# A change to a kernel

A Trainium2 kernel in Tile. Each change is traced through the code before it is run; then its result is given, and at the end why.

## The inputs

From the reference program:

~~~python
D_MODEL = 1024
BATCH = 1
SEQ = 512
DEPTH = 2
MLA_HEADS = 8
MLA_NOPE = 64
MLA_ROPE = 32
MLA_V = 64
MLA_Q_RANK = 256
MLA_KV_RANK = 128
ROPE_BASE = 10000.0
Q_BLOCK = 128
POS_MAX_OFFSET = 4096
MLSTM_HEADS = 4
MLSTM_DH = 64
MLSTM_CHUNK = 64
M_INIT = -1e30
SSD_HEADS = 4
SSD_HEADDIM = 64
SSD_GROUPS = 2
SSD_HPG = SSD_HEADS // SSD_GROUPS
SSD_STATE = 128
SSD_CONV = 5
SSD_CHUNK = 128
MLA_OUT = MLA_HEADS * MLA_V
MLSTM_W = MLSTM_HEADS * MLSTM_DH
SSD_INNER = SSD_HEADS * SSD_HEADDIM
MIX_WIDTH = MLA_OUT + MLSTM_W + SSD_INNER
SSD_CONV_DIM = SSD_INNER + 2 * SSD_GROUPS * SSD_STATE
IN_SIZES = (MLA_Q_RANK, MLA_KV_RANK, MLA_ROPE,
            MLSTM_W, MLSTM_W, MLSTM_W, MLSTM_W, 4 * MLSTM_HEADS,
            SSD_INNER, SSD_CONV_DIM, 2 * SSD_HEADS)
IN_WIDTH = sum(IN_SIZES)
N_GROUPS = 4
EXPERTS_PER_GROUP = 4
N_EXPERTS = N_GROUPS * EXPERTS_PER_GROUP
TOP_K = 2
D_EXPERT = 256
DEEPNORM_ALPHA = (2 * DEPTH) ** 0.25
DEEPNORM_BETA = (8 * DEPTH) ** -0.25
def setup_inputs(seed=0):
    out = dict(first_inputs(seed))
    for name, value in second_inputs(seed + 1).items():
        if name != "x":
            out[name + "_2"] = value
    return out
def setup_inputs(seed=0):
    import zlib
    import numpy as np
    out = dict(_drawn_inputs(seed))
    spreads = {}
    factors = {'mla_q_norm': 8.0,
     'mla_kv_norm': 8.0,
     'mlstm_norm': 8.0,
     'ssd_conv_b': 5.749,
     'ssd_d': 8.0,
     'ssd_norm': 6.686,
     'router_group_b': 7.279,
     'router_expert_b': 8.0,
     'norm_mix_w_2': 3.586,
     'gdn_norm_w_2': 17.921,
     'lru_conv_b_2': 8.977,
     'lru_gate_a_b_2': 198.424,
     'lru_gate_x_b_2': 53.082,
     'norm_mlp_w_2': 11.393,
     'final_norm_w_2': 22.054}
    for name, (base, spread) in spreads.items():
        noise = np.random.default_rng([zlib.crc32(name.encode()), seed]).standard_normal(out[name].shape)
        drawn = base * np.exp(spread * noise) if base else spread * noise
        out[name] = __import__('jax').numpy.asarray(drawn.astype(out[name].dtype))
    for name, factor in factors.items():
        out[name] = (out[name] * factor).astype(out[name].dtype)
    return out
~~~

## The kernel

This version passes the check below. Parts that the changes do not touch are left out, as marked.

~~~python
import math
from contextlib import ExitStack, contextmanager
import concourse.bass as bass
import concourse.tile as tile
from concourse import mybir
F32 = mybir.dt.float32
FR = mybir.dt.float32r
BF = mybir.dt.bfloat16
I32 = mybir.dt.int32
AF = mybir.ActivationFunctionType
OP = mybir.AluOpType
AX = mybir.AxisListType
P = 128
S = 512
NT = S // P
D = 1024
KD = D // P
NEG = -1e30
TCKW = dict(schedule_with_timeline_sim=True)
from itertools import chain as chain_
# ... lines 21 to 35 left out
    def rearrange(self, *a, **k):
        return HL(self.h.rearrange(*a, **k), self.l.rearrange(*a, **k))
# ... lines 38 to 47 left out
class Kernel:
    def __init__(self, tc, a, out, dbg=None, stage=None):
# ... lines 50 to 55 left out
        self.gate = []
# ... lines 57 to 65 left out
    def t(pool, tag, shape, dt=F32, bufs=None):
        kw = {} if bufs is None else {"bufs": bufs}
        return pool.tile(list(shape), dt, name=tag, tag=tag, **kw)
    def hl(self, pool, tag, shape, bufs=None):
        return HL(self.t(pool, tag + "h", shape, FR, bufs), self.t(pool, tag + "l", shape, FR, bufs))
    def ps(self, kind, shape, dt=F32):
        pool = self.banks[kind]
        n = 1
        for s in shape[1:]:
            n *= s
        full = pool.tile([P, 512], dt, name=kind, tag=kind)
        v = full[:shape[0], :n]
        if len(shape) == 3:
            v = v.rearrange("p (a b) -> p a b", b=shape[2])
        elif len(shape) == 4:
            v = v.rearrange("p (a b c) -> p a b c", b=shape[2], c=shape[3])
        return v
    PSUM = {"mix": dict(tr=1, dc=2, sm=3), "att": dict(tr=1, sc=2, pt=2, po=1),
            "moe": dict(tr=2, pg=1, py=1, ht=1, sm=1), "hyb": dict(tr=1, dc=1, sm=4), "mlp": dict(tr=2, dn=3)}
    def psum_for(self, phase):
        self.psx.close()
        for kind, n in self.PSUM[phase].items():
# ... lines 88 to 96 left out
    def split(self, dst, src, heng="act", leng="dve"):
        nc = self.nc
        if heng == "act":
            nc.scalar.copy(dst.h, src)
        elif heng == "pool":
            nc.gpsimd.tensor_scalar(dst.h, src, 1.0, None, op0=OP.mult)
        else:
            nc.vector.tensor_copy(dst.h, src)
        (nc.gpsimd if leng == "pool" else nc.vector).tensor_tensor(dst.l, src, dst.h, op=OP.subtract)
    def split_cols(self, perm, dst, src, heng, leng):
        if perm is None:
            return self.split(dst, src, heng, leng)
        d, s = (x.rearrange("p (g c) -> p g c", c=c) for x, c in ((dst, perm[0]), (src, perm[1])))
        for to, at, n in perm[2]:
# ... lines 111 to 127 stand in the diff
        h = self.t(pool, tag + "_h", [P, n], F32)
        y = self.t(pool, tag + "_y", [P, n], F32)
        v.tensor_scalar(h, x, 0.5 * scale, 0.5 * eps, op0=OP.mult, op1=OP.add)
        v.tensor_scalar(y.bitcast(I32), h.bitcast(I32), -0.5, 1597463007.0 - 2.0 ** 22 - 2.0 ** 31, op0=OP.mult, op1=OP.add)
        for it in range(3):
            to = out if it == 2 else y
            if n == 1:
# ... lines 135 to 151 left out
    def pump(self):
        while self.tasks:
# ... lines 154 to 161 left out
            self.loaded.append(t)
    def load(self, t, rings):
# ... lines 164 to 166 left out
        rings = list(rings)
        for r in rings:
            r.live += 1
        with self.tc.high_priority(self.ahead):
            for k0 in range(0, t.kt, 2 * per):
# ... lines 172 to 175 left out
                g = self.gate.pop(0) if self.gate else None
# ... lines 177 to 181 left out
                for src, at in t.segs:
                    n = src.shape[1]
                    s = src if t.kp else src[k0 * P:(k0 + m) * P]
                    s = s.rearrange("(p k) n -> p k n", p=P) if t.kp else s.rearrange("(k p) n -> p k n", p=P)
                    self.nc.sync.dma_start(rv[:, :, at:at + n], s)
# ... lines 187 to 208 left out
    def _consts(self, tmp):
# ... lines 210 to 213 left out
        self.ident = mk("ident", OP.is_equal)
# ... lines 215 to 222 left out
    def rope_tables(self):
# ... lines 224 to 226 left out
        with ExitStack() as x:
            w = self.pool(x, "rope", side="right")
            pi = self.t(w, "pi", [NT, P], I32)
            nc.sync.dma_start(pi, self.a["positions"].rearrange("b (t p) -> (b t) p", p=P))
            pf4 = self.t(w, "pf4", [NT, P])
            nc.vector.tensor_copy(pf4, pi)
            pp = self.ps("tr", [P, NT])
            nc.tensor.transpose(pp, pf4, self.ident[:NT, :NT])
# ... lines 235 to 237 left out
            for i, f in enumerate(INV_FREQ):
# ... lines 239 to 244 left out
            import numpy as np
            c1 = float(np.float32(6.28125))
            r = 2 * math.pi - c1
            c2 = float(np.float32(np.round(r * 2 ** 20) / 2 ** 20))
            c3 = float(np.float32(r - c2))
# ... lines 250 to 272 left out
            pt = self.ps("tr", [P, NT, P])
            for i in range(NT):
                nc.tensor.transpose(pt[:, i, :], tk[:, i, :], self.ident)
            self.ropeT = self.t(c, "ropeT", [P, S])
            nc.scalar.copy(self.ropeT, pt.rearrange("p t q -> p (t q)"))
    def to_T(self, dst, src, i, gc=None, bc=None, pool=None, rs=None):
        nc = self.nc
        for g in range(KD // 4):
            p = self.ps("tr", [P, 4, P])
            for j in range(4):
                f = 4 * g + j
                if rs is None:
                    nc.tensor.transpose(p[:, j, :], src[:, f * P:(f + 1) * P], self.ident)
                else:
                    nc.tensor.matmul(p[:, j, :], src[:, f * P:(f + 1) * P], rs, start=True, stop=True)
            d = dst[:, 4 * g:4 * g + 4, i * P:(i + 1) * P]
            if gc is None:
# ... lines 290 to 292 left out
            for j in range(4):
                f = 4 * g + j
                if bc is None:
                    nc.scalar.activation(d.h[:, j], p[:, j], AF.Copy, scale=gc[:, f:f + 1])
                    nc.vector.scalar_tensor_tensor(d.l[:, j], p[:, j], gc[:, f:f + 1], d.h[:, j], op0=OP.mult,
                                                   op1=OP.subtract)
                elif f in (3, 6, 7):
                    nc.scalar.activation(y[:, j], p[:, j], AF.Identity, scale=gc[:, f:f + 1], bias=bc[:, f:f + 1])
                else:
                    nc.vector.tensor_scalar(y[:, j], p[:, j], gc[:, f:f + 1], bc[:, f:f + 1], op0=OP.mult, op1=OP.add)
# ... lines 303 to 307 left out
    def tok_steps(self, xT, key, ncols, evac, kd=KD, ks=None, step=KD):
        w = self.take(key)
        ks = ks or list(range(kd))
# ... lines 311 to 335 left out
    def log1pexp(self, pool, tag, x, shape):
        nc, v = self.nc, self.nc.vector
        T = lambda s: self.t(pool, tag + s, shape)
        ab, z, z2, acc = T("a"), T("z"), T("s"), T("c")
        v.scalar_tensor_tensor(ab, x, -1.0, x, op0=OP.mult, op1=OP.max)
        nc.scalar.activation(ab, ab, AF.Exp, scale=-1.0)
# ... lines 342 to 351 left out
    def decay(self, pool, tag, mask, negrow, col, bufs=2):
        nc = self.nc
        p = self.ps("dc", [P, 4, P])
        for h in range(4):
            nc.tensor.transpose(p[:, h, :], negrow[:, h:h + 1].to_broadcast([P, P]), self.ident)
        w = self.t(pool, tag, [P, 4, P], bufs=bufs)
        nc.vector.tensor_tensor(w, mask[:, None, :].to_broadcast([P, 4, P]), p, op=OP.subtract)
        for h in range(4):
            nc.scalar.activation(w[:, h, :], w[:, h, :], AF.Exp, bias=col[:, h:h + 1])
        return w
    def moments(self, pool, r, sums, jk, eps, eng=None):
        nc, v = self.nc, self.nc.vector
        T = lambda tag: self.t(pool, tag, [P, 1], bufs=2)
        nm, ss, rs = T("lnnm"), T("lnss"), T("lnrs")
        if sums.shape[1] > 1:
            sm = T("lnsm")
# ... lines 368 to 370 left out
        nc.scalar.activation(jk, r, AF.Square, bias=nm, accum_out=ss)
# ... lines 372 to 378 left out
    def mixer_layer(self, l):
# ... lines 380 to 392 left out
        pr = self.par
        al, dtb = pr["al"], pr["dtb"]
        gbv = pr["gb"].rearrange("p (d k h) -> p d k h", d=2, k=2)
# ... lines 396 to 434 left out
        with ExitStack() as y:
            at = self.pool(y, f"att{l}")
# ... lines 437 to 460 left out
    def ssd_conv(self, l, m, XT):
        nc, a = self.nc, self.a
        cw = self.par["cw"]
# ... lines 464 to 482 left out
                pt = self.ps("tr", [P, 4, P])
# ... lines 484 to 488 left out
    def ssd_scan(self, l, m, mm_, Z):
# ... lines 490 to 492 left out
        dsk, gn = self.par["dsk"], self.par["sgn"]
# ... lines 494 to 567 left out
            pt = self.ps("tr", [P, 4, P])
# ... lines 569 to 571 left out
    def mlstm_gates(self, m, IG, Bc, Bt):
        nc, v = self.nc, self.nc.vector
        U = self.t(m, "U", [P, 2, 16])
# ... lines 575 to 581 left out
        dg = self.t(m, "dg", [32, 32])
# ... lines 583 to 623 left out
                pt = self.ps("tr", [P, 4, P])
# ... lines 625 to 632 left out
    def mlstm(self, l, m, XT):
# ... lines 634 to 658 left out
        for c in range(NT):
            if c == AT:
                self.proj_tok(XT, (l, "o"), 256, lambda i, p: nc.scalar.activation(To[:, i, :], p, AF.Tanh, scale=0.5))
# ... lines 662 to 714 left out
    def mla_in(self, l, m, tmp, XT):
        nc, a, v = self.nc, self.a, self.nc.vector
        gcol = self.par["gcol"]
# ... lines 718 to 725 left out
        pq = self.ps("tr", [P, 2, NT])
        ms = self.t(m, "ms", [P, 2, NT])
        for n, fs in enumerate(((0, 1), (2,))):
# ... lines 729 to 736 left out
        for n, fs in enumerate(((0, 1), (2,))):
            pr = self.ps("tr", [P, NT, P])
            for i in range(NT):
                nc.tensor.transpose(pr[:, i, :], rs[:, n, i:i + 1].to_broadcast([P, P]), self.ident)
            for f in fs:
                c = C[f]
                v.tensor_tensor(c, c, pr.rearrange("p t q -> p (t q)"), op=OP.mult)
                nc.scalar.activation(cT.h[:, f, :], c, AF.Copy, scale=gcol[:, f:f + 1])
                v.scalar_tensor_tensor(cT.l[:, f, :], c, gcol[:, f:f + 1], cT.h[:, f, :], op0=OP.mult, op1=OP.subtract)
    def rope_keys(self, m, KR):
# ... lines 747 to 756 left out
        pt = self.ps("tr", [P, NT, P])
        for i in range(NT):
            nc.tensor.transpose(pt[:, i, :], kr[:, i].rearrange("p j e -> p (j e)"), self.ident)
        self.KT = [self.hl(m, f"KT{j}", [P, 2, S]) for j in range(2)]
        src = pt[64:128].rearrange("p t q -> p (t q)")
        for K in self.KT:
            for e in range(2):
                self.split(HL(K.h[64:128, e], K.l[64:128, e]), src)
    def mla(self, l, m, yb, yc):
        nc, v = self.nc, self.nc.vector
        cT, KT = self.cT, self.KT
        scale = 96 ** -0.5
# ... lines 769 to 778 left out
        def keys(j):
            wk = W[j // 2][1]
            for e in range(2):
                at = (2 * j + e) % 4 * P
                p = self.ps("mm", [64, S])
                self.mm(p, wk[:, at:at + 64], cT[:, 2, :])
                self.split(HL(KT[j % 2].h[0:64, e], KT[j % 2].l[0:64, e]), p)
        def query(h):
            wq = W[h // 4][0]
            p = self.ps("mm", [P, S])
            at = h % 4 * P
            for k in range(2):
                self.mm(p, wq[k][:, at:at + P], cT[:, k, :], start=k == 0, stop=k == 1)
# ... lines 792 to 798 left out
        def scores(h, i):
# ... lines 800 to 803 left out
            v.tensor_scalar(mx, mx, -scale, None, op0=OP.mult)
            hd[h, i] = self.t(m, "pr", [P, S], bufs=2)
            nc.scalar.activation(hd[h, i], p, AF.Exp, bias=mx, scale=scale)
        def turn(h, i):
            pr = hd[h, i]
            pt = self.ps("pt", [P, 4, P])
            for k in range(4):
                nc.tensor.transpose(pt[:, k, :], pr[:, k * P:(k + 1) * P], self.ident)
# ... lines 812 to 836 left out
        for u in range(32 + 3):
            h, i = divmod(u, 4)
# ... lines 839 to 846 left out
            if 2 <= u < 34:
                turn(*divmod(u - 2, 4))
            if u >= 3:
                values(*divmod(u - 3, 4))
# ... lines 851 to 875 left out
    def moe_consts(self):
# ... lines 877 to 883 left out
        with ExitStack() as x:
# ... lines 885 to 895 left out
            nc.gpsimd.iota(tk[:, :, 0], pattern=[[0, NT]], base=0, channel_multiplier=1,
                           allow_small_or_imprecise_dtypes=True)
            nc.gpsimd.iota(tk[:, :, 1], pattern=[[P, NT]], base=0, channel_multiplier=0,
                           allow_small_or_imprecise_dtypes=True)
            nc.vector.tensor_copy(self.tokc, tk)
            self.tokp = self.t(c, "tokp", [P, 1])
# ... lines 902 to 921 stand in the diff
        rb = self.t(pool, "eth", [P, 256], bufs=2)[:, 0:KD * 20].rearrange("p (k n) -> p k n", n=20)
        pm = self.ps("ht", [P, 2, 20])
        for n, w in ((1, rb), (0, rw)):
            nc.vector.tensor_tensor(w, rw, gc[:, n * KD:(n + 1) * KD][:, :, None].to_broadcast([P, KD, 20]), op=OP.mult)
            s = self.t(pool, f"rs{n}", [P, 20])
            nc.vector.tensor_reduce(s, w.rearrange("p k n -> p n k"), axis=AX.X, op=OP.add)
            nc.tensor.matmul(pm[:, n], self.ones, s, start=True, stop=True)
        nc.vector.scalar_tensor_tensor(rw, pm[:, 0][:, None, :].to_broadcast([P, KD, 20]), -1.0 / D, rw,
                                       op0=OP.mult, op1=OP.add)
        nc.vector.tensor_tensor(bias, bias, pm[:, 1], op=OP.add)
    def expert(self, pool, parts, idx, store, n=CAP):
        nc, v = self.nc, self.nc.vector
        G = self.t(pool, "G", [P, D], bufs=4)
        self.rows.append(G)
# ... lines 936 to 939 left out
        for g in range(2):
            p = self.ps("tr", [P, 4, n])
            for j in range(4):
                nc.tensor.transpose(p[:, j, :], G[:n, 4 * g + j:D:KD], self.ident[:n, :n])
# ... lines 944 to 948 left out
            with parts[q] as w:
                for k in range(KD):
                    self.mm(pg[:, q * 256:(q + 1) * 256], GT[:, k, :], w[k], start=k == 0, stop=k == KD - 1)
        th = self.t(pool, "eth", [P, 256], bufs=2)[:n]
        nc.scalar.activation(th, pg[:, 0:256], AF.Tanh, scale=0.5)
        v.scalar_tensor_tensor(th, th, 1.0, pg[:, 0:256], op0=OP.add, op1=OP.mult)
# ... lines 955 to 960 stand in the diff
        hT = self.hl(pool, "hT", [P, 2, P], bufs=2)[:, :, 0:n]
        self.split(hT, pt)
        yield
        Y = self.t(pool, "Ye", [P, D], bufs=2)[:n]
        with parts[2] as w:
            for z in range(2):
# ... lines 967 to 994 left out
    def part_now(self, src, kt, ncols, raw, ring):
        raws, self.raws = self.raws, [raw]
        t = Task(None, None, [(src, 0)], kt, ncols, True)
# ... lines 998 to 1002 left out
    def route(self, pool, LG):
        nc, v = self.nc, self.nc.vector
        T = lambda tag, shape, dt=F32: self.t(pool, tag, shape, dt)
        G = 4 * NT
        b4 = lambda ap: ap[:, :, None].to_broadcast([P, ap.shape[1], 4])
        def top(tag, x):
            n = x.shape[1]
            t = T(tag + "t", [P, n, 4])
            m, mm = T(tag + "x", [P, n]), T(tag + "m", [P, n])
# ... lines 1012 to 1017 left out
        el = T("el", [P, G, 4])
        v.tensor_copy(el.rearrange("p (t g) e -> p t g e", g=4), LG[:, :, 4:20].rearrange("p t (g e) -> p t g e", e=4))
        m1, o1 = top("o1", el)
        e2 = T("e2", [P, G, 4])
# ... lines 1022 to 1025 left out
        ge = T("ge", [P, NT, 4])
        v.tensor_tensor(ge, gl, b4(gm), op=OP.subtract)
        nc.scalar.activation(ge, ge, AF.Exp)
        gp = T("gp", [P, NT])
        v.tensor_reduce(gp, ge, axis=AX.X, op=OP.add)
        v.reciprocal(gp, gp)
        w1, w2 = T("w1", [P, NT]), T("w2", [P, NT])
# ... lines 1033 to 1041 left out
        M = [T("M1", [P, NT, 16]), T("M2", [P, NT, 16])]
# ... lines 1043 to 1045 left out
        Mb = T("Mb", [P, NT, 16], BF)
# ... lines 1047 to 1054 left out
        PM = T("PM", [P, 16, NT + 2])
        q = T("q", [P, NT, 16])
        v.scalar_tensor_tensor(PM[:, :, 0:NT], pp[:, 0:NT].rearrange("p t e -> p e t"), 1.0,
                               Mb.rearrange("p t e -> p e t"), op0=OP.add, op1=OP.mult)
        PS = T("PS", [P, NT, 16])
        v.tensor_copy(PS, pp[:, 0:NT])
        ct = T("ct", [P, 16])
        v.tensor_copy(ct, pp[:, NT, :])
        cnt = T("cnt", [P, 1], I32)
        with nc.allow_low_precision("counts up to 512"):
            v.tensor_reduce(cnt, ct, axis=AX.X, op=OP.max)
        ov, oc = T("ov", [P, 16]), T("oc", [P, 16])
# ... lines 1067 to 1078 left out
        rows = []
        for n, m_ in enumerate(M):
            v.tensor_tensor(m_, m_, PS, op=OP.mult)
            r = T(f"row{n}", [P, NT], I32)
            with nc.allow_low_precision("whole numbers below 4096"):
                v.tensor_reduce(r, m_, axis=AX.X, op=OP.add)
            rows.append(r)
        return (w1, w2), rows, PM, cnt
    def overflow(self, l, pool, PM, raw, ring):
        nc, tc, a, v = self.nc, self.tc, self.a, self.nc.vector
        nc.sync.dma_start(self.PMd.rearrange("e p t -> p e t"), PM, allow_slow_non_contiguous=True)
        wg = a["expert_w_gate"][l].rearrange("e d f -> (e d) f")
        wu = a["expert_w_up"][l].rearrange("e d f -> (e d) f")
        wd = a["expert_w_down"][l].rearrange("e f d -> (e f) d")
# ... lines 1093 to 1119 left out
    def level_masks(self, room):
# ... lines 1121 to 1123 left out
        exact = dict(allow_small_or_imprecise_dtypes=True)
        j = room[:, 4, 0:1].bitcast(I32)
        nc.gpsimd.iota(j, pattern=[[0, 1]], base=0, channel_multiplier=1)
        ji, jf = room[:, 4, 8:13].bitcast(I32), room[:, 4, 16:21]
# ... lines 1128 to 1130 left out
        for n in range(5):
            b = 1 << n
            f, o = room[:, n % 2, 0:32], room[:, 2 + n % 2, 0:32]
# ... lines 1134 to 1140 left out
    def rms(self, pool, out, x, g, eps=1e-6, jk=None, eng=None):
# ... lines 1142 to 1150 left out
        if g is None:
            nc.scalar.activation(out, x, AF.Copy, scale=rs)
# ... lines 1153 to 1167 left out
    def hybrid(self, R, load_R, finish):
# ... lines 1169 to 1176 left out
        room = [R[:, j // 2, j % 2 * S:j % 2 * S + S] for j in range(6)]
        room, other = room[:4], room[4:]
# ... lines 1179 to 1181 left out
        dtb, al = self.par["dtb"][:, 0:4], self.par["al"][:, 0:4]
        def evac_z(q):
            def f(i, p):
                n = 256
                tz = self.t(me, "tz", [P, 256])[:, :n]
                nc.scalar.activation(tz, p[:, :n], AF.Tanh, scale=0.5)
                v.scalar_tensor_tensor(Z[:, i, n * q:n * q + n], tz, 1.0, p[:, :n], op0=OP.add, op1=OP.mult)
                if q:
                    v.tensor_copy(BA[:, 0, i, :], p[:, 256:260])
                    v.tensor_tensor(BA[:, 1, i, :], p[:, 260:264], dtb, op=OP.add)
# ... lines 1192 to 1194 left out
        cw = self.par["cw"]
# ... lines 1196 to 1200 left out
        def evac_qkv(f, p):
            ac = self.conv4(m, p, lambda k: cw[:, 12 * k + f:12 * k + f + 1], None)
            th = other[f % 2]
            nc.scalar.activation(th, ac, AF.Tanh)
            kind, h = divmod(f, 4)
            dst = (qT[:, h, :], kT[:, h, :], ac)[kind]
            v.scalar_tensor_tensor(dst, th, 1.0, ac, op0=OP.add, op1=OP.mult)
            pt = self.ps("tr", [P, 4, P])
            for c in range(NT):
                nc.tensor.transpose(pt[:, c, :], dst[:, c * P:(c + 1) * P], self.ident)
# ... lines 1211 to 1217 left out
        for n, nm in enumerate(("lru_gate_a_w_2", "lru_gate_x_w_2")):
# ... lines 1219 to 1221 left out
        lc = self.par["lc"]
        v.tensor_scalar(lc[:, 20:28], lc[:, 20:28], 0.5, None, op0=OP.mult)
        ap = lc[:, 28:32]
# ... lines 1225 to 1230 left out
        def evac_x(f, p):
            xr = self.conv4(m, p, lambda k: lc[:, 4 * k + f:4 * k + f + 1], lc[:, 16 + f:17 + f])
            tt = [other[f % 2], room[f]]
            for n in range(2):
                pg = self.ps("tr", [P, S])
# ... lines 1236 to 1256 left out
        nc.scalar.activation(LO, LO, AF.Sqrt, scale=-1.0)
# ... lines 1258 to 1315 left out
        def prep(c):
# ... lines 1317 to 1345 left out
            for n in range(1, 5):
                T = T1_(f"T32{c}")
# ... lines 1348 to 1363 left out
            T = T1_(f"T32{c}")
# ... lines 1365 to 1380 left out
            T = X64
# ... lines 1382 to 1393 left out
        def chain(c):
            cs, hs = slice(c * P, (c + 1) * P), slice(4 * c, 4 * c + 4)
            col = lambda x, h: x[:, 4 * c + h:4 * c + h + 1]
            QK, XTr = ready.pop(c)
            O = h4(vtm[:, c, :])
# ... lines 1399 to 1401 left out
            T, U = O, T2("U")
            if c > 0:
# ... lines 1404 to 1406 left out
                T = T2("T")
# ... lines 1408 to 1428 left out
            if c > 0:
                for h in range(4):
                    v.scalar_tensor_tensor(O[:, h], pa[:, h], col(rq, h), O[:, h], op0=OP.mult, op1=OP.add)
# ... lines 1432 to 1447 left out
        def evac_g(f, p):
            x2, w = (other, room[0:2], room[2:4])[f % 3]
# ... lines 1450 to 1452 left out
            nc.scalar.activation(w, w, AF.Tanh, scale=math.sqrt(2.0 / math.pi))
            v.scalar_tensor_tensor(w, w, 1.0, p, op0=OP.add, op1=OP.mult)
            v.scalar_tensor_tensor(LO[:, f, :], w, 0.5, LO[:, f, :], op0=OP.mult, op1=OP.mult)
        def others():
            yield from self.tok_steps(XT, ("z", 0), 256, evac_z(0), step=4)
            gn = self.par["sgn"][:, 0:P]
# ... lines 1459 to 1462 left out
        def chunk(c):
            yield from prep(c)
            while c > 0 and now[0] < there.get(c - 1, now[0] + 1):
# ... lines 1466 to 1476 left out
        def feed(c):
            pt = self.ps(("tr", "dc")[c % 2], [P, 4, P])
            for f in range(4):
                nc.tensor.transpose(pt[:, f, :], Z[:, c, f * P:(f + 1) * P], self.ident)
            self.split(mix[0][:, 0:4, c * P:(c + 1) * P], pt)
        def out_steps():
            mix.append(self.new_act())
# ... lines 1484 to 1488 left out
            for i in range(NT):
                while now[0] < fed.get(i, now[0] + 1):
# ... lines 1491 to 1508 left out
        with self.tc.manual_schedule(engines={mybir.EngineType.PE}):
            gs = {c: chunk(c) for c in range(NT)}
            due = {c: 0.0 for c in range(NT)}
            small = 0.0
            while gs:
                if small >= SMALL and between() is None:
                    small = 0.0
                for c in sorted(gs):
# ... lines 1517 to 1526 left out
                    if r[0]:
                        small = small + r[0] if r[0] < 0.8 else 0.0
                    break
                else:
                    if between() is None:
                        small = 0.0
# ... lines 1533 to 1570 left out
    def second(self):
        nc, a, v = self.nc, self.a, self.nc.vector
        with ExitStack() as c:
            rp = self.pool(c, "res2")
            R = self.t(rp, "R", [P, NT, D])
# ... lines 1576 to 1585 left out
            self.bcast_load(g, a["norm_mlp_w_2"][0], D)
            g2 = self.t(rp, "lg2", [P, D])
            self.bcast_load(g2, a["final_norm_w_2"], D)
# ... lines 1589 to 1607 left out
    def plan(self):
        a, T = self.a, []
        add = lambda *z, **k: T.append(Task(*z, **k))
        for l in range(2 if self.stage != "second" else 0):
            w = a["w_in"][l]
            col = lambda at, n: [(w[:, at:at + n], 0)]
            add((l, "C"), "m", [(w[:, 1440:1712], 0), (w[:, 2480:2488], 272), (w[:, 384:416], 280)], KD, 312)
            for j in range(3):
                add((l, "cv", j), "m", col(1712 + 256 * j, 256), KD, 256)
            for j in range(2):
                add((l, "a", j), "m", col(256 * j, 256 - 128 * j), KD, 256 - 128 * j)
            for j in range(2):
                add((l, "qk", j), "m", col(416 + 256 * j, 256), KD, 256)
            add((l, "v"), "m", col(928, 256), KD, 256)
            add((l, "o"), "m", col(1184, 256), KD, 256)
            for h in range(2):
                add((l, "uq", h), "m", [(a["mla_w_uq"][l][:, h * 384:(h + 1) * 384], 0)], 2, 512,
                    perm=(128, 96, [(0, 0, 96), (96, 80, 16), (112, 64, 16)]))
                add((l, "ukv", h), "m", [(a["mla_w_ukv"][l][:, h * 512:(h + 1) * 512], 0)], 1, 512)
            for q in range(4):
                add((l, "out", q), "m" if q < 2 else "x", [(a["w_out"][l][:, q * 256:(q + 1) * 256], 0)], KD, 256)
            for e in range(17):
                if e < 16:
                    add((l, "g", e), "x", [(a["expert_w_gate"][l, e], 0)], KD, 256, kp=True)
                    add((l, "u", e), "x", [(a["expert_w_up"][l, e], 0)], KD, 256, kp=True)
                if e > 0:
                    add((l, "d", e - 1), "x", [(a["expert_w_down"][l, e - 1], 0)], 2, D, kp=True)
        w = a["w_in_2"][0]
# ... lines 1636 to 1638 left out
        for n, at in (("lx", 2056), ("lg", 2568)):
            for j in range(2):
                add((n, j), "m", [(w[:, at + 256 * j:at + 256 * j + 256], 0)], KD, 256)
            if n == "lx":
                add(("z", 0), "m", [(w[:, 1536:1792], 0)], KD, 256)
        for q in range(4):
            add(("out2", q), "m", [(a["w_out_2"][0][:, q * 256:(q + 1) * 256], 0)], KD, 256)
        w1, w2 = a["w_ff1_2"][0], a["w_ff2_2"][0]
# ... lines 1647 to 1654 left out
        return T
    def run(self):
        nc, a = self.nc, self.a
        with ExitStack() as ctx:
            self.cpool = self.pool(ctx, "const")
            self.ppool = self.pool(ctx, "par")
# ... lines 1661 to 1671 left out
            with ExitStack() as c2:
                xp = self.pool(c2, "x0", bufs=4, side="right")
                xt = []
                with self.tc.high_priority():
                    for i in range(NT):
                        xt.append(self.t(xp, "xt", [P, D]))
# ... lines 1678 to 1681 left out
                if self.stage == "second":
                    g = self.t(xp, "lg", [P, D], bufs=1)
                    self.bcast_load(g, a["norm_mix_w_2"][0], D)
                for i in range(NT):
                    src = xt[i]
                    if self.stage == "second":
                        nc.sync.dma_start(self.X2d[i * P:(i + 1) * P, :], src)
                        src = self.t(xp, "nrm", [P, D], bufs=2)
                        self.rms(xp, src, xt[i], g)
# ... lines 1691 to 1700 stand in the diff
                    self.moe_consts()
                    for l in range(2):
                        self.layer(l)
# ... lines 1704 to 1736 stand in the diff
        self.new_act = lambda: self.hl(pool, "actT", [P, KD, S])
        return self.new_act()
    def layer(self, l):
        nc, tc, a, v = self.nc, self.tc, self.a, self.nc.vector
        mixT = self.mixer_layer(l)
        self.ctx.close()
        tok = lambda i: slice(i * P, (i + 1) * P)
        with ExitStack() as c:
            mo = self.pool(c, f"moe{l}")
            R = self.t(mo, "R", [P, NT, D])
            src = a["x"][0] if l == 0 else self.X2d
            for i in range(NT):
                nc.sync.dma_start(R[:, i], src[tok(i), :])
            if l:
                gb = [self.t(mo, "Ye", [P, D], bufs=2) for _ in range(2)]
                for t, n in zip(gb, ("ln2_g", "ln2_b")):
                    self.bcast_load(t, a[n][l - 1], D)
                for i in (1, 0, 2, 3):
                    e = nc.gpsimd if i % 2 else v
                    e.tensor_tensor(R[:, i], R[:, i], gb[0], op=OP.mult)
                    e.tensor_tensor(R[:, i], R[:, i], gb[1], op=OP.add)
            halves = lambda: self.t(mo, "raw", [P, 2 * UNIT]).rearrange("p (z d) -> p z d", z=2)
            gb = halves()
            gb = [gb[:, z] for z in range(2)]
            for t, n in zip(gb, ("ln1_g", "ln1_b")):
                self.bcast_load(t, a[n][l], D)
            self.psum_for("moe")
            rw, bias, gc = self.router_weights(l, mo)
# ... lines 1765 to 1769 left out
            sums = self.t(mo, "sums", [P, NT, 4])
            LG = self.t(mo, "LG", [P, NT, 20])
            def fin(i, q, p):
                r = R[:, i, q * 256:(q + 1) * 256]
                v.scalar_tensor_tensor(r, r, 2 ** 0.5, p, op0=OP.mult, op1=OP.add, accum_out=sums[:, i, q:q + 1])
                if q == 1 and i == 0:
                    self.router_fold(mo, rw, bias, gc)
                if q < 3:
                    return
                xt = self.t(mo, "Ye", [P, D], bufs=2)
                for g in range(2):
                    p = self.ps("tr", [P, 4 * P])
                    for j in range(4):
                        f = 4 * g + j
                        nc.tensor.transpose(p[:, j * P:(j + 1) * P], R[:, i, f * P:(f + 1) * P], self.ident)
                    (nc.vector.tensor_copy if g else nc.scalar.copy)(xt[:, g * 512:(g + 1) * 512], p)
                r = R[:, i]
                nm, rs = self.moments(mo, r, sums[:, i], self.t(mo, "G", [P, D], bufs=4), 1e-5)
                u = self.t(mo, "G", [P, D], bufs=4)
                v.scalar_tensor_tensor(u, r, nm, gb[0], op0=OP.add, op1=OP.mult)
                for k in range(KD):
                    nc.tensor.matmul(pl[:, i, :], xt[:, k * P:(k + 1) * P], rw[:, k], start=k == 0, stop=k == KD - 1)
                v.scalar_tensor_tensor(LG[:, i], pl[:, i], rs, bias, op0=OP.mult, op1=OP.add)
                v.scalar_tensor_tensor(r, u, rs, gb[1], op0=OP.mult, op1=OP.add)
# ... lines 1794 to 1797 left out
            x2 = ExitStack()
            raw2 = Ring(self.pool(x2, f"yraw{l}", bufs=4, side="right"), 4)
            self.rows = rows_in = []
            ord_ = [self.raw0, raw1] + [raw2] * 4 + [self.raw0, raw1]
            self.gate = [{'N': None, 'R': R[:, 3]}.get(z) if z in 'NR' else (lambda e=int(z): rows_in[e]) for z in 'NNNNRR1122']
            self.set_phase("x", ord_ + [Ring(mo, 1)], [self.ring0] * 4 + [ring1] * 2, [("act", "pool")])
# ... lines 1804 to 1826 stand in the diff
                    next(ex[s])
                for z in (1, 2, 3):
                    if s - z in ex:
                        next(ex[s - z])
            if l == 1:
                gb = halves()
# ... lines 1833 to 1838 stand in the diff
            ring2 = Ring(self.pool(x2, f"oring{l}", bufs=4, side="right"), 4)
            with tc.If(n > CAP):
                self.overflow(l, mo, PM, raw1, ring2)
            x2.close()
            x1.close()
            XT = self.open_act()
            Yg = [self.t(mo, tag, [P, D], bufs=n) for tag, n in [("GTl", 2)] * 2 + [("G", 4)] * 4 + [("GTh", 2)] * 2 * l]
# ... lines 1846 to 1849 left out
            for i in range(NT):
                for j in range(2):
                    nc.gpsimd.indirect_dma_start(out=Yg[i][j], out_offset=None, in_=self.Yd,
                                                 in_offset=bass.IndirectOffsetOnAxis(ap=rows[j][:, i:i + 1], axis=0))
            self.gate = [Yg[3][0]] * 2
            for i in range(NT):
                r = R[:, i]
                if l == 0 or i < 2:
                    v.scalar_tensor_tensor(r, Yg[i][0], wts[0][:, i:i + 1], r, op0=OP.mult, op1=OP.add)
                    v.scalar_tensor_tensor(r, Yg[i][1], wts[1][:, i:i + 1], r, op0=OP.mult, op1=OP.add,
                                           accum_out=sums[:, i, 0:1])
                else:
                    for hf in range(2):
                        py = self.ps(("pg", "py")[hf], [P, 512])
                        hs = slice(hf * 512, (hf + 1) * 512)
                        for j in range(2):
                            nc.tensor.matmul(py, dg[:, j, i], Yg[i][j][:, hs], start=j == 0, stop=j == 1)
                        v.scalar_tensor_tensor(r[:, hs], py, 1.0, r[:, hs], op0=OP.mult, op1=OP.add,
                                               accum_out=sums[:, i, hf:hf + 1])
                nm, rs = self.moments(mo, r, sums[:, i, 0:1 if l == 0 or i < 2 else 2], Yg[i][0], 0.5e-5, nc.gpsimd if i < 2 and l == 0 else v)
                xh = Yg[i][1]
                if l == 0:
                    v.tensor_tensor(nm, nm, rs, op=OP.mult)
                    nc.scalar.activation(xh, r, AF.Identity, scale=rs, bias=nm)
                    nc.sync.dma_start(self.X2d[tok(i), :], xh)
                    self.to_T(XT, xh, i, gc=gc[:, 0:KD], bc=gc[:, KD:2 * KD], pool=mo)
                    continue
                v.scalar_tensor_tensor(xh, r, nm, gb[0], op0=OP.add, op1=OP.mult)
                v.scalar_tensor_tensor(r, xh, rs, gb[1], op0=OP.mult, op1=OP.add)
                rs = self.rms(mo, None, r, None, jk=Yg[i][0])
                rd = self.t(mo, "ehh", [P, 2, P], bufs=2)[:, 0]
                nc.scalar.activation(rd, self.ident, AF.Copy, scale=rs)
                nc.sync.dma_start(self.X2d[tok(i), :], r)
                self.dump("x2_1", r, i)
                self.to_T(XT, r, i, gc=gc, pool=mo, rs=rd)
# ... lines 1885 to 1897 stand in the diff
    import concourse.bacc as bacc
# ... lines 1899 to 1906 stand in the diff
    with tile.TileContext(nc, **TCKW) as tc:
        Kernel(tc, a, out).run()
    r = run_bass_kernel_spmd(nc, [arrays], core_ids=[0])
    return r.results[0]["out_0_dram"]
~~~

## The check

Each version is built for the chip and then run in the instruction-level simulator with its race detector on. The run must end, and the outputs must be finite and agree with the reference within bounds. A version can fail by a data race, a semaphore race, a deadlock, NaN or inf, wrong values, a read of memory that it has not written, or a refusal by the build. The simulator fills memory that was never written with NaN and refuses most reads of bytes that still belong to an earlier tile. Tile gives a tile its slot at its first write; tiles of one tag take their slots in the order in which the code first writes them, while other ready work may be reordered; a deadlock over slots is found when the kernel is built.

## Change 1, to the kernel above

~~~diff
--- before.py
+++ after.py
@@ -111,17 +111,6 @@
             self.split(HL(d.h[:, :, to:to + n], d.l[:, :, to:to + n]), s[:, :, at:at + n], heng, leng)
     def bcast_load(self, tile_, src, n):
         self.nc.sync.dma_start(tile_, bass.AP(tensor=src.tensor, offset=src.offset, ap=[[0, P], [1, n]]))
-    def cols(self, pool, tag, rows, n, room=None):
-        r = self.t(pool, "colr", [P, P])[:n]
-        at = 0
-        for src in rows:
-            self.nc.sync.dma_start(r[at:at + src.shape[0], :], src)
-            at += src.shape[0]
-        p = self.ps("tr", [P, n])
-        self.nc.tensor.transpose(p, r, self.ident[:n, :n])
-        c = self.t(pool, tag, [P, room or n])[:, :n]
-        self.nc.vector.tensor_copy(c, p)
-        return c
     def rsqrt(self, pool, tag, out, x, n, scale=1.0, eps=0.0, eng=None):
         v = self.nc.vector
         w = self.t(pool, tag + "_w", [P, n], F32)
@@ -902,20 +891,13 @@
             nc.vector.tensor_copy(self.tokp, tk[:, 0, 0:1])
         nc.vector.memset(self.onesb, 1.0)
     def router_weights(self, l, pool):
-        nc, a = self.nc, self.a
+        nc, src = self.nc, self.a[f"router{l}"]
         rw = self.t(pool, "rw", [P, KD, 20])
-        nc.sync.dma_start(rw[:, :, 0:4], a["router_group_w"][l].rearrange("(k p) g -> p k g", p=P),
-                          allow_slow_non_contiguous=True)
-        for g in range(4):
-            nc.sync.dma_start(rw[:, :, 4 + 4 * g:8 + 4 * g], a["router_expert_w"][l, g].rearrange("(k p) e -> p k e", p=P),
-                              allow_slow_non_contiguous=True)
+        nc.sync.dma_start(rw.rearrange("p k n -> p (k n)"), src[:, 0:KD * 20])
         bias = self.t(pool, "rb", [P, 20])
-        self.bcast_load(bias[:, 0:4], a["router_group_b"][l], 4)
-        self.bcast_load(bias[:, 4:20], a["router_expert_b"][l], 16)
+        nc.sync.dma_start(bias, src[:, KD * 20:KD * 20 + 20])
         gc = self.t(pool, "rg", [P, 2 * KD])
-        for n, z in enumerate("gb"):
-            nc.sync.dma_start(gc[:, n * KD:(n + 1) * KD], a["ln1_" + z][l].rearrange("(k p) -> p k", p=P),
-                              allow_slow_non_contiguous=True)
+        nc.sync.dma_start(gc, src[:, KD * 20 + 20:])
         return rw, bias, gc
     def router_fold(self, pool, rw, bias, gc):
         nc = self.nc
@@ -955,6 +937,7 @@
         hh = self.t(pool, "ehh", [P, 2, P], bufs=2)[:n]
         v.scalar_tensor_tensor(hh.rearrange("t f p -> t p f"), th.rearrange("t (p f) -> t p f", f=2), 0.5,
                                pg[:, 256:512].rearrange("t (p f) -> t p f", f=2), op0=OP.mult, op1=OP.mult)
+        self.last = hh[:, 0, :]
         pt = self.ps("ht", [P, 2, n])
         for f in range(2):
             nc.tensor.transpose(pt[:, f, :], hh[:, f, :], self.ident[:n, :n])
@@ -1691,10 +1674,12 @@
                     self.to_T(self.actT, src, i)
             if self.stage == "second":
                 self.params(2)
+                self.params_done()
                 with ExitStack() as x:
                     self.level_masks(self.t(self.pool(x, "lvw"), "lvw", [P, KD, P]))
             else:
                 self.params(0)
+                self.params_done()
                 with ExitStack() as c1:
                     self.cpool1 = self.pool(c1, "const1")
                     self.rope_tables()
@@ -1704,33 +1689,15 @@
             self.second()
             self.psx.close()
     def params(self, l):
-        a, m = self.a, self.ppool
         self.par = r = {}
-        def row(tag, n, width, src):
-            r[tag] = self.t(m, tag, [P, width])
-            self.bcast_load(r[tag][:, 0:n], src, n)
-        fp = lambda ap: ap.rearrange("(f p) -> f p", p=P)
-        if l < 2:
-            row("gb", 16, 16, a["mlstm_gate_bias"][l])
-            row("dtb", 8, 8, a["ssd_dt_bias"][l])
-            row("al", 8, 8, a["ssd_a_log"][l])
-            row("dsk", 4, 4, a["ssd_d"][l])
-            r["cw"] = self.cols(m, "cw", [a["ssd_conv_w"][l].rearrange("k (f p) -> (k f) p", p=P),
-                                          fp(a["ssd_conv_b"][l])], 36, 48)
-            r["gcol"] = self.cols(m, "gcol", [fp(a["mla_q_norm"][l]), fp(a["mla_kv_norm"][l])], 3, 32)
-            row("sgn", 256, 256, a["ssd_norm"][l])
-            row("mng", 256, 256, a["mlstm_norm"][l])
-        else:
-            row("dtb", 4, 8, a["gdn_dt_bias_2"][0])
-            row("al", 4, 8, a["gdn_A_log_2"][0])
-            r["cw"] = self.cols(m, "cw", [a["gdn_conv_w_2"][0].rearrange("k (f p) -> (k f) p", p=P)], 48, 48)
-            row("sgn", P, 256, a["gdn_norm_w_2"][0])
-            r["lc"] = self.cols(m, "gcol", [a["lru_conv_w_2"][0].rearrange("k (f p) -> (k f) p", p=P),
-                                            fp(a["lru_conv_b_2"][0]),
-                                            a["lru_gate_a_b_2"][0].rearrange("(f b) j -> f (b j)", b=2),
-                                            a["lru_gate_x_b_2"][0].rearrange("(f b) j -> f (b j)", b=2),
-                                            fp(a["lru_a_param_2"][0])], 32, 32)
-        self.nc.vector.tensor_scalar(r["cw"], r["cw"], 0.5, None, op0=OP.mult)
+        width = dict(dtb=8, al=8, sgn=256, cw=48, gcol=32, lc=32, gc=16)
+        at = 0
+        for tag, n in ROWS[l]:
+            r[tag] = t = self.t(self.ppool, "gcol" if tag == "lc" else tag, [P, width.get(tag, n)])
+            self.nc.sync.dma_start(t[:, 0:n], self.a[f"small{l}"][:, at:at + n])
+            at += n
+    def params_done(self):
+        self.nc.vector.tensor_scalar(self.par["cw"], self.par["cw"], 0.5, None, op0=OP.mult)
     def open_act(self):
         self.actx = ExitStack()
         pool = self.pool(self.actx, "act", side="right")
@@ -1804,23 +1771,19 @@
             wts, rows, PM, cnt = self.route(mo, LG)
             n = nc.values_load(cnt[0:1, 0:1], min_val=0, max_val=S)
             ex = {}
-            fp = lambda ap: ap.rearrange("(f p) -> f p", p=P)
+            if l:
+                dg = self.t(mo, "dg", [P, 2, NT, P])
             store = lambda e: lambda y: nc.sync.dma_start(self.Yd[e * CAP:e * CAP + CAP, :], y)
             for s in range(16 + 4):
                 if s == 8 and l == 0:
                     self.level_masks(self.t(mo, "GTh", [P, KD, P], bufs=2))
                 if s == 0:
                     self.pat = [("act", "dve")]
-                if s == 10:
-                    if l == 0:
-                        gc = self.cols(self.ppool, "gc2", [fp(a["ln2_g"][l]), fp(a["ln2_b"][l])], 2 * KD)
-                    else:
-                        gc = self.cols(self.ppool, "gc2", [fp(a["norm_mix_w_2"][0])], KD, 2 * KD)
-                        dg = self.t(mo, "dg", [P, 2, NT, P])
-                        for j in range(2):
-                            for i in range(NT):
-                                nc.scalar.activation(dg[:, j, i], self.ident, AF.Copy, scale=wts[j][:, i:i + 1])
+                if s == 1:
                     self.params(l + 1)
+                if l and 4 <= s < 12:
+                    j, i = divmod(s - 4, NT)
+                    nc.scalar.activation(dg[:, j, i], self.ident, AF.Copy, scale=wts[j][:, i:i + 1])
                 if s < 16:
                     idx = self.slot_ids(mo, PM[:, s, :], 0, "idx")
                     ex[s] = self.expert(mo, [self.part((l, z, s)) for z in "gud"], idx, store(s))
@@ -1833,6 +1796,9 @@
                 gb = [gb[:, z] for z in range(2)]
                 for t, nm in zip(gb, ("ln2_g", "ln2_b")):
                     self.bcast_load(t, a[nm][l], D)
+            gc = self.par["gc"]
+            self.params_done()
+            self.gate = [self.last] * 2
             self.set_phase("m", [self.raw0], [self.ring0], [("act", "dve")])
             x2.close()
             x2 = ExitStack()
@@ -1885,13 +1851,33 @@
             self.actT = XT
 def NCv_col(x):
     return x
-NAMES = ['x', 'positions', 'w_in', 'mla_q_norm', 'mla_kv_norm', 'mla_w_uq', 'mla_w_ukv', 'mlstm_gate_bias',
-         'mlstm_norm', 'ssd_conv_w', 'ssd_conv_b', 'ssd_dt_bias', 'ssd_a_log', 'ssd_d', 'ssd_norm', 'w_out', 'ln1_g',
-         'ln1_b', 'router_group_w', 'router_group_b', 'router_expert_w', 'router_expert_b', 'expert_w_gate',
-         'expert_w_up', 'expert_w_down', 'ln2_g', 'ln2_b', 'norm_mix_w_2', 'w_in_2', 'gdn_conv_w_2', 'gdn_A_log_2',
-         'gdn_dt_bias_2', 'gdn_norm_w_2', 'lru_conv_w_2', 'lru_conv_b_2', 'lru_gate_a_w_2', 'lru_gate_a_b_2',
-         'lru_gate_x_w_2', 'lru_gate_x_b_2', 'lru_a_param_2', 'w_out_2', 'norm_mlp_w_2', 'w_ff1_2', 'w_ff2_2',
-         'final_norm_w_2']
+NAMES = ['x', 'positions', 'w_in', 'mla_w_uq', 'mla_w_ukv', 'w_out', 'ln1_g', 'ln1_b', 'expert_w_gate', 'expert_w_up',
+         'expert_w_down', 'ln2_g', 'ln2_b', 'norm_mix_w_2', 'w_in_2', 'lru_gate_a_w_2', 'lru_gate_x_w_2', 'w_out_2',
+         'norm_mlp_w_2', 'w_ff1_2', 'w_ff2_2', 'final_norm_w_2']
+ROWS = [[("gb", 16), ("dtb", 8), ("al", 8), ("dsk", 4), ("sgn", 256), ("mng", 256), ("cw", 36), ("gcol", 3)]] * 2
+ROWS = [ROWS[0], ROWS[1] + [("gc", 2 * KD)],
+         [("dtb", 4), ("al", 4), ("sgn", P), ("cw", 48), ("lc", 32), ("gc", KD)]]
+def layouts(x):
+    import numpy as np
+    row = lambda z: np.tile(np.reshape(z, (1, -1)), (P, 1))
+    col = lambda *z: np.concatenate([np.reshape(y, (-1, P)) for y in z]).T
+    out = {}
+    for l in range(2):
+        small = [row(x[n][l]) for n in ("mlstm_gate_bias", "ssd_dt_bias", "ssd_a_log", "ssd_d", "ssd_norm", "mlstm_norm")]
+        small += [col(x["ssd_conv_w"][l], x["ssd_conv_b"][l]), col(x["mla_q_norm"][l], x["mla_kv_norm"][l])]
+        if l:
+            small.append(col(x["ln2_g"][0], x["ln2_b"][0]))
+        out[f"small{l}"] = np.concatenate(small, 1)
+        w = np.concatenate([x["router_group_w"][l]] + list(x["router_expert_w"][l]), 1)
+        w = w.reshape(KD, P, 20).transpose(1, 0, 2).reshape(P, KD * 20)
+        out[f"router{l}"] = np.concatenate([w, row(x["router_group_b"][l]), row(x["router_expert_b"][l]),
+                                            col(x["ln1_g"][l], x["ln1_b"][l])], 1)
+    gates = [np.reshape(x[n][0], (4, P)) for n in ("lru_gate_a_b_2", "lru_gate_x_b_2")]
+    out["small2"] = np.concatenate([row(x["gdn_dt_bias_2"][0]), row(x["gdn_A_log_2"][0]), row(x["gdn_norm_w_2"][0]),
+                                    col(x["gdn_conv_w_2"][0]),
+                                    col(x["lru_conv_w_2"][0], x["lru_conv_b_2"][0], *gates, x["lru_a_param_2"][0]),
+                                    col(x["norm_mix_w_2"][0])], 1)
+    return {n: np.ascontiguousarray(z) for n, z in out.items()}
 _OUT = ((1, S, D), "float32")
 def kernel(**inputs):
     import numpy as np
@@ -1899,8 +1885,8 @@
     from concourse.bass_utils import run_bass_kernel_spmd
     nc = bacc.Bacc("TRN2", target_bir_lowering=False, num_devices=1)
     arrays, a = {}, {}
-    for name in NAMES:
-        x = np.ascontiguousarray(inputs[name])
+    inputs = {n: np.asarray(z) for n, z in inputs.items()}
+    for name, x in [(n, np.ascontiguousarray(inputs[n])) for n in NAMES] + list(layouts(inputs).items()):
         arrays[f"in_{name}_dram"] = x
         a[name] = nc.dram_tensor(f"in_{name}_dram", x.shape, mybir.dt.from_np(x.dtype), kind="ExternalInput").ap()
     out = nc.dram_tensor("out_0_dram", _OUT[0], F32, kind="ExternalOutput").ap()
~~~

### Trace

1. Inventory, in diff order.
 - `cols` goes, and with it the tile `colr`, a PSUM `tr` tile, a PE transpose and a vector copy per call.
 - `router_weights` takes `rw`, `rb`, `rg` from one DRAM array `router{l}`.
 - `expert` stores `self.last = hh[:, 0, :]` (tag `ehh`, 2 slots).
 - `run` calls `params_done` after `params`.
 - `params` becomes a loop over `ROWS[l]` with a `width` table.
 - `params_done` holds the 0.5 scaling of `cw`.
 - `layer`: `dg` is created before the expert loop and written at s = 4..11. `params(l + 1)` moves from s = 10 to s = 1. `gc` comes from `self.par["gc"]`. `self.gate = [self.last] * 2` is set before phase "m".
 - `NAMES` shrinks, and `ROWS` and `layouts` are added. `kernel` converts and appends the packed arrays.

2. `cols` removed. Its returned view was `self.t(pool, tag, [P, room or n])[:, :n]`, so every later reader saw exactly the n columns that the copy filled. The replacement must keep that limit or fill the room; step 6 returns to this.

3. Router packing. `w` joins [1024, 4] with four [1024, 4] arrays to [1024, 20]. Reshaping to (8, 128, 20), transposing to (128, 8, 20) and flattening gives 160 columns, equal to `(k p) g -> p k g` for each block. Bias follows at 160..179 as 4 + 16. `col(ln1_g, ln1_b)` makes rows of 128, 8 + 8 of them, transposed to [128, 16], at 180..195. The reads are `0:KD * 20`, `KD * 20:KD * 20 + 20` and `KD * 20 + 20:`, so widths 160, 20, 16 match `rw`, `rb`, `rg`. Every byte of the three tiles is written.

4. Packed small rows. For l = 0 the list in `layouts` is gb 16, dtb 8, al 8, dsk 4, sgn 256, mng 256, conv, norm. This is the order of `ROWS[0]`. The convolution part is 5 × 768 / 128 = 30 rows plus 768 / 128 = 6, which makes 36. The norm part is 256 / 128 + 128 / 128 = 3. For l = 1, 16 more columns hold `ln2_g[0]`, `ln2_b[0]`. They are consumed in layer 0, where `params(1)` has replaced `self.par`; `gc[:, 0:KD]` and `gc[:, KD:2 * KD]` are then scale and bias, as before.

5. Small array 2: 4, 4, 128, 48, 32, 8. The 32 are conv weights 16, conv bias 4, two gates of 4 each after `reshape(4, P)`, and the parameter 4. The old rearrangement `(f b) j -> f (b j)` has the same row-major order. `gc` has 8 written columns in a 16-wide tile. `to_T` indexes `gc[:, f:f + 1]` with f from 0 to 7, so the printed readers stay inside the written part.

6. Is the same true of `cw`? The width table has `cw=48`. In `params(0)`, n = 36, so `r[tag] = t = self.t(..., [P, width.get(tag, n)])` puts the whole [128, 48] tile in `self.par["cw"]`. The only write is `dma_start(t[:, 0:n], ...)`, columns 0..35, bytes 0..143 of 192 in each partition. `params_done` then runs `tensor_scalar(self.par["cw"], self.par["cw"], 0.5, None, op0=OP.mult)` without a slice. Its input is 48 columns, so columns 36..47, 48 bytes on each of 128 partitions, are read with no writer.

7. Could something else fill those bytes first? Between the two calls in `run` nothing stands: `self.params(0)` is followed directly by `self.params_done()`. The tile is the first of its tag in `ppool`, and the loop writes no other part of it. The vector instruction depends on the 36-column DMA, but that ordering supplies no data for the other 12. This holds under every schedule. The products in columns 36..47 are never useful for layers 0 and 1, but the instruction itself reads them.

8. The second occurrence: `params(1)` at s = 1 of layer 0 again writes 36 of 48, and `params_done` after the expert loop again reads all 48. For `params(2)` n = 48 and the read is fully covered. Other partly written tiles are `dtb`, `al` (4 of 8), `sgn` (128 of 256), `gcol` (3 of 32) and `gc` (8 of 16). The hybrid code slices `[:, 0:4]` and `[:, 0:P]`; the MLA code takes `gcol[:, f:f + 1]` for f = 0..2. Only `cw` is taken whole in printed code.

9. Moving `params(l + 1)` to s = 1. `mixer_layer(l)` has been fully traced before the expert loop, and its readers hold the old tiles. New DMAs to the same tags wait for those readers through Tile's dependencies. No printed expert code reads `self.par`. The scaling of `cw` after the loop precedes the next mixer's trace, so no layer would see unscaled weights.

10. `dg` writes. `divmod(s - 4, NT)` gives (0, 0) at s = 4, (0, 3) at 7, (1, 0) at 8 and (1, 3) at 11. All eight 128 × 128 blocks exist before the matmuls with `dg[:, j, i]`. The ACTIVATE takes an SBUF input and a per-partition `wts` scale, both legal for ScalarE.

11. The gate. After s = 15 started and the drain trips ran, `self.last` is expert 15's `hh`, written by `scalar_tensor_tensor` before this line. How `load` reads the gate stands in left-out lines 177 to 181, so nothing is inferred there. The reassignment to `[Yg[3][0]] * 2` follows later as before.

12. Build matters. `small{l}[:, at:at + n]` is a two-dimensional DRAM slice with contiguous rows, and `t[:, 0:n]` is a plain SBUF destination. `ppool` loses `colr` (512 bytes) and renames `gc2` to `gc`; space shrinks. Removed inputs have no printed reader left.

13. Weighing. The packing, slots and order hold. The fault is the unsliced `cw` in `params_done`, met first at the start of the run and certain on every schedule: 12 columns never written. It should be reported as a read of unwritten memory; the same bytes would show as NaN if only values were inspected. A pass remains possible only if a read whose results are never used is tolerated.

Verdict before the run: it reads memory that it has not written, or goes out of bounds (chance of passing: 17 in 100).

### Result

The version read memory that it had not written, or went out of bounds.

~~~text
RuntimeError: Attempt to read data for sbuf tensor cw_208 (id: 33) accessed memory that's partially uninitialized
~~~

## Trying a fix

Step 6 found it: `cw_208` is the 48-column `cw` tile with 36 columns loaded, read whole in `params_done`. The stored entry must end at `n`. Slicing it in `params` does that for `cw` in both layers and also bounds `dtb`, `al`, `sgn`, `gcol` and `gc`.

~~~diff
--- before.py
+++ after.py
@@ -1694,5 +1694,5 @@
         at = 0
         for tag, n in ROWS[l]:
-            r[tag] = t = self.t(self.ppool, "gcol" if tag == "lc" else tag, [P, width.get(tag, n)])
+            r[tag] = t = self.t(self.ppool, "gcol" if tag == "lc" else tag, [P, width.get(tag, n)])[:, 0:n]
             self.nc.sync.dma_start(t[:, 0:n], self.a[f"small{l}"][:, at:at + n])
             at += n
~~~

Each stored view now covers exactly the columns its DMA writes, so the scaling reads 36 columns in layers 0 and 1 and 48 in the last part. Slots keep their widths, so the space total is unchanged. Printed readers stay within the views. The remaining risks are a left-out reader that wants the full width and the new gate on `self.last`, whose use in `load` is left out. Both look smaller than the cured fault. Chance of passing: 81 in 100.

The patched version passed the check.

The run confirms that with each stored view ended at `n` the version passes; the patched version was not run on a chip. The patch cures the fault: `params_done` now reads only the columns that the DMA writes. It adds no order and gives up no part of the change. The views of `dtb`, `al`, `sgn`, `gcol` and `gc` are trimmed by the same line wherever fewer columns are loaded than the tile holds, and no run tested that part alone.

## Why change 1 failed

The deciding rule is the check's: a VectorE read of memory that was never written is refused, whether or not the products are used later. Before change 1, `cols` ended in `[:, :n]`, so the same unsliced scaling saw only the columns that its vector copy had filled.

On a chip the extra columns would hold arbitrary bits, halved in place. VectorE works element by element here, so the loaded columns stay right, and only the checker objects.

The trace in hindsight. Step 6 decided it, from the unsliced view and the two widths; steps 7 and 8 added that nothing fills the gap and that `params(1)` repeats it. The other counts come out the same when recounted: 3 columns for the norms, 16 + 4 + 8 + 4 = 32 for `lc`, 160 + 20 + 16 = 196 for the router array. Step 11 leans on left-out lines for how the gate is used and for where the expert's yields fall, and says so only for the former. The pass of the patched version settles, for the simulator, the doubts on the packing order, the early `params(l + 1)`, the `dg` writes and the gate. No second fault showed.

To carry over. When a helper that returned a view trimmed to the filled columns is replaced by code that stores the whole tile, compare the written width with the width every whole-tile reader takes, for each layer's n against the padded shape.
